# A change to a kernel

A Trainium2 kernel in raw Bass. Each change is traced through the code before it is run; then its result is given, and at the end why.

## The inputs

From the reference program:

~~~python
D_MODEL = 1024
BATCH = 1
SEQ = 256
DEPTH = 2
DEC_BATCH = 8
DEC_SEQ = 4
PAST_LEN = 2048
PAGE_SIZE = 128
N_EVEN = (DEPTH + 1) // 2
N_ODD = DEPTH // 2
CONV_W = 4
EPS = 1e-6
D_RNN = D_MODEL
LRU_BLOCKS = 8
LRU_BW = D_RNN // LRU_BLOCKS
LRU_C = 8.0
D_INNER = 2 * D_MODEL
SSD_HEADDIM = 64
SSD_HEADS = D_INNER // SSD_HEADDIM
SSD_GROUPS = 4
SSD_HPG = SSD_HEADS // SSD_GROUPS
SSD_STATE = 128
SSD_CONV_DIM = D_INNER + 2 * SSD_GROUPS * SSD_STATE
SSD_IN_DIM = D_INNER + SSD_CONV_DIM + SSD_HEADS
SSD_CHUNK = 128
N_MEM = 256
MEM_HEADS = 4
MEM_HD = D_MODEL // MEM_HEADS
D_FF = 2816
N_EXPERTS = 8
TOP_K = 2
D_FF_EXPERT = 3584
kernel_name = 'hybrid_rglru_ssd_memxattn_decode_step'
~~~

The reference program's inputs, by name, type and shape:

~~~text
x_prompt: float32 [1, 256, 1024]
x_sample: float32 [8, 4, 1024]
state_lru_h: float32 [1, 8, 1024]
state_lru_conv: float32 [1, 8, 3, 1024]
state_ssd: float32 [1, 8, 32, 64, 128]
state_ssd_conv: float32 [1, 8, 3, 3072]
cache_mem_k: float32 [2, 8, 256, 4, 256]
cache_mem_v: float32 [2, 8, 256, 4, 256]
mem_prompt: float32 [1, 256, 1024]
norm_mix: float32 [2, 1024]
norm_mem: float32 [2, 1024]
norm_memkv: float32 [2, 1024]
norm_ffn: float32 [2, 1024]
norm_final: float32 [1024]
lru_w_in: float32 [1, 1024, 2048]
lru_conv_w: float32 [1, 4, 1024]
lru_conv_b: float32 [1, 1024]
lru_w_a: float32 [1, 8, 128, 128]
lru_b_a: float32 [1, 1024]
lru_w_x: float32 [1, 8, 128, 128]
lru_b_x: float32 [1, 1024]
lru_lam: float32 [1, 1024]
lru_w_out: float32 [1, 1024, 1024]
ssd_w_in: float32 [1, 1024, 5152]
ssd_conv_w: float32 [1, 4, 3072]
ssd_conv_b: float32 [1, 3072]
ssd_dt_bias: float32 [1, 32]
ssd_a_log: float32 [1, 32]
ssd_d: float32 [1, 32]
ssd_norm_g: float32 [1, 2048]
ssd_w_out: float32 [1, 2048, 1024]
mem_w_q: float32 [2, 1024, 1024]
mem_w_k: float32 [2, 1024, 1024]
mem_w_v: float32 [2, 1024, 1024]
mem_w_o: float32 [2, 1024, 1024]
ffn_w1: float32 [1, 1024, 2816]
ffn_w3: float32 [1, 1024, 2816]
ffn_w2: float32 [1, 2816, 1024]
moe_router: float32 [1, 1024, 8]
moe_w1: float32 [1, 8, 1024, 3584]
moe_w3: float32 [1, 8, 1024, 3584]
moe_w2: float32 [1, 8, 3584, 1024]
~~~

## The kernel

This version passes the check below. Parts that the changes do not touch are left out, as marked.

~~~python
from contextlib import ExitStack
import concourse.bass as bass
from concourse import mybir
F32 = mybir.dt.float32
F32R = mybir.dt.float32r
I32 = mybir.dt.int32
ALU = mybir.AluOpType
ACT = mybir.ActivationFunctionType
AX = mybir.AxisListType
P = 128
D = 1024
KD = D // P
# ... lines 13 to 15 left out
NT = SEQ + NB * TS
TOK = [(0, 128), (128, 128), (256, 32)]
# ... lines 18 to 24 left out
GROUPS = 4
# ... lines 26 to 28 left out
KF = FF // P
NE = 8
ROWS_BLOCKS = 3 * NE + 3
FIRST_BLOCK = (1, NE + 2)
FE = 3584
KFE = FE // P
# ... lines 35 to 38 left out
RAW = 7
HL = 7
CPE = 3 * KFE
PRESPLIT = {3: (0, 1), 4: (2,), 5: (3, 4), 6: (5,)}
NPRE = sum(len(ps) for ps in PRESPLIT.values())
THIRD = (D + 2) // 3
# ... lines 45 to 66 left out
def plan():
# ... lines 68 to 74 left out
    first = memory(0)
# ... lines 76 to 144 left out
PLAN = plan()
# ... lines 146 to 154 left out
    at, free = [], {}
# ... lines 156 to 176 left out
NRING = len(RING)
# ... lines 178 to 180 left out
def build_program(nc, t):
    NEED = []
    for _, _, chunks in PLAN:
# ... lines 184 to 187 left out
    for g, (key, eng, _) in enumerate(PLAN):
# ... lines 189 to 197 left out
    ALL_FULL, ALL_FREED = len(PLAN), freed_n["dve"]
    LAST_OF = {BANK[g]: g for g in range(len(PLAN)) if PLAN[g][1]}
    with ExitStack() as ctx:
        def sem(name):
            return ctx.enter_context(nc.semaphore(name))
        base = -(-nc.sbuf_base // 64) * 64
        arena = nc.alloc_sbuf_tensor("arena", [P, (nc.sbuf_usable_end - base) // 4 - 64], F32)
        def at(name, shape, dtype, offset):
            return nc.alloc_sbuf_tensor_at(name, [P] + shape, dtype, offset=offset, align_bytes=4)
# ... lines 207 to 212 left out
        SLOT = KD * NT * 4
        S = [area + i * SLOT for i in range(11)]
        tail = S[10] + SLOT
# ... lines 216 to 222 left out
        def par(name):
            a, n = SMALL[name]
            return small[:, a:a + n]
        ident, tri, ones = par("ident"), par("tri"), par("ones")
        eps = par("eps")
# ... lines 228 to 335 left out
        unread = at("unread", [1], F32, S[2] + 8192 + 128)
# ... lines 337 to 342 left out
        x_tok = at("x_tok", [3, D], F32, S[1])
# ... lines 344 to 347 left out
        o_g = o_e + 3072 + 1152 + 8192
# ... lines 349 to 353 left out
        ye = at("ye", [D], F32, o_g + 8192 + KFE * 1024)
        y_rows = at("y_rows", [6, D], F32, o_g + 8192)
        o_r = o_g + 8192 + KFE * 1024 + 4096
        lg = at("lg", [3, NE], F32, o_r)
        cmp1 = at("cmp1", [3, NE, NE], F32, o_r + 128)
        cmp2 = at("cmp2", [3, NE, NE], F32, o_r + 896)
        rank = at("rank", [3, NE], F32, o_r + 1664)
        m1 = at("m1", [3, NE], F32, o_r + 1760)
        m2 = at("m2", [3, NE], F32, o_r + 1856)
        v12 = at("v12", [4, 3], F32, o_r + 1952)
        pos = at("pos", [3, NE], F32, o_r + 2048)
        row = at("row", [3, NE], F32, o_r + 2144)
        far = at("far", [2, 3, NE], F32, o_r + 2240)
        msk = at("msk", [3, NE], F32, o_r + 2432)
        own_row = at("own_row", [2, 3], F32, o_r + 2528)
        row_i = at("row_i", [2, 3], I32, o_r + 2592)
        g12 = at("g12", [2, 3], F32, o_r + 2656)
        ss = at("ss", [3], F32, o_r + 2720)
        rms = at("rms", [3], F32, o_r + 2752)
        inv = at("inv", [3], F32, o_r + 2784)
# ... lines 374 to 383 stand in the diff
        x_in = sem("x_in")
        mem_in = [sem(f"mem_in{i}") for i in range(2)]
        warm = sem("warm")
        prev_in = sem("prev_in")
# ... lines 388 to 396 left out
        full = sem("full")
# ... lines 398 to 425 left out
        yh_done = sem("yh_done")
        yl_done = sem("yl_done")
# ... lines 428 to 463 left out
        ysq_done = sem("ysq_done")
        msk_done = sem("msk_done")
        sel_done = sem("sel_done")
        xp_done = sem("xp_done")
# ... lines 468 to 473 stand in the diff
        row_done = sem("row_done")
        rows_out = sem("rows_out")
        rows_back = [sem(f"rows_back{m}") for m in range(3)]
        sum_done = sem("sum_done")
        ss_done = sem("ss_done")
        rms_done = sem("rms_done")
        class Pass:
            def __init__(self, c):
                def s(name):
                    return sem(f"{name}_{c}")
# ... lines 484 to 495 left out
                self.gl = s("e_gl")
                self.ye = s("e_ye")
                self.y_out = s("e_y_out")
                self.y_free = s("e_y_free")
# ... lines 500 to 505 stand in the diff
        for j in range(KD):
            for c in range(-(-KF * j // 8) - (1 if KF * j % 8 else 0), -(-KF * (j + 1) // 8)):
                CHUNK_GROUP[NEED[KEY["f2", 0]] - -(-KF // 8) + c] = KEY["f2", j]
        for l in range(2):
# ... lines 510 to 570 left out
        def _(sp):
            sp.dma_start(memx_g[:, 0:MEM_HALF], t["mem"][:, 0:MEM_HALF]).then_inc(mem_in[0], 16)
            def keys_home(l):
                if l == 0:
                    sp.wait_ge(full, KEY["v", 1, 1, 1] + 1)
                    sp.wait_ge(y_done, KD)
                else:
                    sp.wait_ge(y_done, KD + GROUPS)
                    sp.wait_ge(full, KEY["state", 1, GROUPS - 1] + 1)
                first = NEED[KEY["s scores", l, 0]] - 2
                for k in range(first, first + HOMES):
                    sp.dma_start(landing_place(k), t["stream"][k, :, :]).then_inc(landing(k)[0], 16)
            for i in range(NSTAT):
                kind, n = PLACE[i]
                if TAKER[i] == KEY["xbc", SOON_AT]:
                    sp.wait_ge(full, KEY["f2", KD - 1] + 1)
# ... lines 587 to 593 left out
                if kind == "split":
                    sp.wait_ge(full, CHUNK_GROUP[CHUNK_OF[SPLIT_BEFORE[i]]] + 1)
                elif n >= RAW:
# ... lines 597 to 599 left out
                    else:
                        sp.wait_ge(full, TAKER[before] + 1)
# ... lines 602 to 610 left out
            def experts(c):
                s = PASSES[c]
                with sp.Fori(0, VIRTUAL[c][1] // NE) as turn:
                    with sp.Fori(0, NE) as e:
                        for p in range(CPE):
                            src = t["experts"][bass.ds(e * CPE + p, 1), :, :].rearrange("a p n -> p (a n)")
                            sp.wait_ge(s.lo, turn * (NE * CPE) + e * CPE + p + 1)
# ... lines 618 to 627 left out
        def _(act):
# ... lines 629 to 669 left out
            def token_rows(first, last):
                for i in range(first, last):
                    rows, m, cols = TOK[i % 3][1], i % 3, i // 3 * 512
# ... lines 673 to 863 left out
            def gates(c0, n):
                for c in range(c0, c0 + n):
                    b = ready(("z", c), NT)
                    for i in range(SOON):
                        if 1152 * (c + 1) > 18432 - 4096 * (i + 1):
                            act.wait_ge(full, KEY["y off", i // 2] + 1)
# ... lines 870 to 872 left out
            act.activation(dec[:, :, :], dec[:, :, :], ACT.Exp).then_inc(dec_done, 1)
            act.activation(cdec[:, :], last_dec[:, :], ACT.Exp).then_inc(dec_done, 1)
            act.activation(dec4[:, :], dec4[:, :], ACT.Exp)
            act.activation(ea4[:, :], acs4[:, :], ACT.Exp)
            act.activation(mt4[:, :], mt4[:, :], ACT.Exp).then_inc(ex_done, 1)
            b = ready("s decay", NB * HEADS)
            act.wait_ge(silu_done, NXBC)
            act.activation(sdec[:, :], b, ACT.Exp).then_inc(act_freed, 1)
            gates(0, 1)
            b = ready(("bt", 2), P)
            act.activation(bt4[:, :], b, ACT.Copy).then_inc(act_freed, 1)
            act.wait_ge(zero_done, 3)
            act.activation(own(cm, GROUPS), by_sequence(bc[:, 4:8, SEQ:NT]), ACT.Copy).then_inc(sh_done, 1)
            gates(1, 3)
            def send(b):
                hi_upto(AHEAD[KEY["s state", b, GROUPS - 1]])
                for half in range(2):
                    k = 2 * (b % 2) + half
                    act.wait_ge(sn_done, 4 * b + 2 * half + 2)
                    act.dma_start(t["out_ssd_s"][b, half], s_new[k][:, :]).then_inc(state_out[k], 16)
# ... lines 893 to 897 left out
            for tt, (c0, n) in enumerate(TOK[:2]):
                b = ready(("bt", tt), rows=n)
                act.activation(bt[0:n, :], b, ACT.Copy).then_inc(act_freed, 1)
                def state_part(hb):
# ... lines 902 to 904 left out
                    act.activation(eb[:, :], b, ACT.Exp).then_inc(act_freed, 1)
# ... lines 906 to 909 left out
                for hb in range(8):
                    k = tt * 8 + hb
                    b = ready(("ab", tt, hb), 4 * n, n)
                    if k >= 4:
                        act.wait_ge(full, KEY["y", (k - 4) // 8, (k - 4) % 8] + 1)
# ... lines 915 to 922 left out
                if tt == 0:
                    for g in range(GROUPS):
                        b = ready(("state", 0, g))
                        act.activation(s_a[:, g * 512:(g + 1) * 512], b, ACT.Copy).then_inc(act_freed, 1)
# ... lines 927 to 929 left out
            act.activation(grt[:, :], b, ACT.Sqrt, bias=eps[:, 0:1], scale=GROUPS / DI).then_inc(act_freed, 1)
            for g in range(GROUPS):
                act.wait_ge(y_done, KD + g + 1)
                act.activation(y_hi[:, 4 * g:4 * g + 4, :], y[:, 4 * g:4 * g + 4, :], ACT.Copy) \
                    .then_inc(yh_done, 1)
# ... lines 935 to 945 left out
            def experts(c):
                s = PASSES[c]
                def hi(e, p):
                    slot = (NRING + p) % RAW
                    first = 16 * ((NRING + p) // RAW) if c == 0 else REST_USES + 16 * (p // RAW)
                    act.wait_ge(s.landed[slot], e * (16 * CPE // RAW) + first + 16)
                    act.wait_ge(s.used, e * CPE + p + 1)
                    act.activation(w_hi[:, (NSPLIT + p) % HL, :], raw[:, slot, :], ACT.Copy) \
                        .then_inc(s.hi, 1)
                nv = VIRTUAL[c][1]
                def rows_hi(done):
                    for half in range(2):
                        act.wait_ge(s.gather, done + half + 1)
                        act.activation(xe_hi[:, half * 512:half * 512 + 512], ps[:, half, :], ACT.Copy) \
# ... lines 960 to 968 stand in the diff
                            hi(e, done)
                            done += 1
                    ahead(HL - 1)
                    act.wait_ge(s.used, e * CPE + HL)
                    act.wait_ge(s.y_free, e + 1)
# ... lines 974 to 979 stand in the diff
                        if f >= 1:
                            ahead(8 * f + 4 + HL)
                            act.wait_ge(s.turn, e * FB + f)
                            act.activation(gt_hi[:, 4 * f - 4:4 * f, :], ps[:, 4, :], ACT.Copy) \
                                .then_inc(s.gh, 1)
                    ahead(8 * FB + 2 + HL - 1)
                    act.wait_ge(s.turn, e * FB + FB)
                    act.activation(gt_hi[:, 4 * FB - 4:4 * FB, :], ps[:, 4, :], ACT.Copy).then_inc(s.gh, 1)
                    ahead(8 * FB + 16 + HL - 1)
# ... lines 989 to 1007 stand in the diff
                act.activation(rms[0:n, m:m + 1], ss[0:n, m:m + 1], ACT.Sqrt, bias=eps[0:n, 0:1], scale=1.0 / D) \
                    .then_inc(rms_done, 1)
            for m, (c0, n) in enumerate(TOK):
                act.wait_ge(fin_done, m + 1)
                act.dma_start(t["out_x"][c0:c0 + n, :], y_rows[0:n, 2 * m + 1, :]).then_inc(x_out, 16)
            act.wait_ge(x_out, 48)
        @block.vector
        def _(dve):
            ptr, steps = [0], [0]
            def lo_upto(n):
                while ptr[0] < min(n, NSPLIT):
# ... lines 1019 to 1021 left out
                    dve.tensor_tensor(w_lo[:, o % HL, :], landing_place(k),
                                      w_hi[:, o % HL, :].bitcast(F32), ALU.subtract).then_inc(lo_done, 1)
# ... lines 1024 to 1028 left out
            def ready(key, n=512, rows=P):
                g = KEY[key]
                lo_upto(behind(g))
                dve.wait_ge(full, g + 1)
# ... lines 1033 to 1036 left out
            def link(ins):
                steps[0] += 1
                ins.then_inc(chain, 1)
                dve.wait_ge(chain, steps[0])
            def lo_half(dst, src, hi, done):
                dve.tensor_tensor(dst, src, hi.bitcast(F32), ALU.subtract).then_inc(done, 1)
            def scaled_lo(lo, src, gain, hi, j, count):
                dve.wait_ge(hh_done, count)
                dve.scalar_tensor_tensor(lo[:, j, :], src[:, j, :], gain[:, j:j + 1], hi[:, j, :].bitcast(F32),
                                         ALU.mult, ALU.subtract).then_inc(hl_done, 1)
            def inverse(n):
                link(dve.reciprocal(rs[:, :], rt[:, :]))
                dve.engine_nop().then_inc(rs_done, 1)
            def low_rows(i):
                n, m, cols = TOK[i % 3][1], i % 3, i // 3 * 512
# ... lines 1052 to 1054 left out
            def residual(key, gain, count=None):
                for j in range(KD):
                    b = ready(key + (j,), NT)
                    dve.tensor_tensor(x[:, j, :], x[:, j, :], b, ALU.add).then_inc(dve_freed, 1)
                    if gain is not None and j:
                        scaled_lo(h_lo, x, gain, h_hi, j - 1, count + j)
                    if (key, j) == (("mem out", 1), 1):
                        lo_upto(NSPLIT)
                        dve.wait_ge(lo_done, NSPLIT)
                        dve.engine_nop().then_inc(PASSES[0].lo, RAW)
                    for p in PRESPLIT.get(j, ()) if key == ("mem out", 1) else ():
                        dve.wait_ge(PASSES[0].hi, p + 1)
                        dve.tensor_tensor(w_lo[:, (NSPLIT + p) % HL, :], raw[:, (NRING + p) % RAW, :],
                                          w_hi[:, (NSPLIT + p) % HL, :].bitcast(F32), ALU.subtract) \
                            .then_inc(PASSES[0].lo, 1)
# ... lines 1070 to 1076 left out
            def softplus(z, n, turn):
                dve.scalar_tensor_tensor(sp[:, 0, 0:n], z, -1.0, z, ALU.mult, ALU.max).then_inc(sp_abs, 1)
                dve.wait_ge(sp_exp, turn)
                dve.tensor_scalar(sp[:, 2, 0:n], sp[:, 1, 0:n], 1.0, None, ALU.add).then_inc(sp_sum, 1)
# ... lines 1081 to 1090 left out
            def conv_tile(out, src, tmp, w, done):
# ... lines 1092 to 1098 left out
                dve.scalar_tensor_tensor(out[:, SEQ:NT].rearrange("p (b w) -> p b w", w=TS),
                                         samples(src[:, PS0:PADW], TS + CW - 1, k, TS), w[:, k:k + 1],
                                         samples(tmp[:, PS0:PADW], TS + CW - 1, 0, TS),
                                         ALU.mult, ALU.add).then_inc(done, 1)
# ... lines 1103 to 1112 left out
            dve.engine_nop().then_inc(rs_done, 1)
            def key_tile(l, j, ahead=None):
                g = KEY["k", l, j]
                lo_upto(behind(g) if ahead is None else ahead)
                dve.wait_ge(full, g + 1)
# ... lines 1118 to 1382 left out
            for tt, (c0, n) in enumerate(TOK[:2]):
# ... lines 1384 to 1387 left out
                dve.tensor_tensor(cbm[0:n, 0:4 * n].rearrange("p (g l) -> p g l", g=4),
                                  b.rearrange("p (g l) -> p g l", g=4),
                                  mask.unsqueeze(1).broadcast_to([n, 4, n]), ALU.mult).then_inc(cbm_done, 1)
                dve.engine_nop().then_inc(dve_freed, 1)
# ... lines 1392 to 1396 left out
                def mix(hb):
# ... lines 1398 to 1404 left out
                    if tt == 1:
                        act_read(("state ab", hb))
                        if hb:
                            dve.wait_ge(full, KEY["y", 1, hb - 1] + 1)
# ... lines 1409 to 1432 left out
            for g in range(GROUPS + 1):
                if g < GROUPS:
# ... lines 1435 to 1440 left out
                    dve.engine_nop().then_inc(dve_freed, 1)
                if g:
                    tiles = slice(4 * g - 4, 4 * g)
                    dve.wait_ge(yh_done, KD + g)
# ... lines 1445 to 1448 left out
            for g in range(GROUPS):
                b = ready(("state", 1, g))
                dve.tensor_tensor(s_b[:, g * 512:(g + 1) * 512], s_a[:, g * 512:(g + 1) * 512], b,
                                  ALU.add).then_inc(sb_done, 1)
                dve.engine_nop().then_inc(dve_freed, 1)
# ... lines 1454 to 1470 left out
            dve.engine_nop().then_inc(dve_freed, 1)
# ... lines 1472 to 1481 left out
            dve.tensor_tensor(msk[:, :, :], m1[:, :, :], m2[:, :, :], ALU.add).then_inc(msk_done, 1)
# ... lines 1483 to 1488 left out
            dve.tensor_tensor(xt_lo[:, :, 0:2], columns, xt_hi[:, :, 0:2].bitcast(F32), ALU.subtract) \
                .then_inc(sel_done, 1)
            low_rows(3)
            b = ready("pos", 3 * NE)
            link(dve.tensor_copy(pos[:, :, :].rearrange("p a m -> p (a m)"), b))
            dve.engine_nop().then_inc(dve_freed, 1)
            for m, (_, n) in enumerate(TOK):
                dve.scalar_tensor_tensor(sel0[0:n, m, :], par("iota")[0:n, :], pos[0:n, m, 0:1],
                                         msk[0:n, m, 0:1].broadcast_to([n, P]), ALU.is_equal, ALU.mult) \
                    .then_inc(sel_done, 1)
            for i in (4, 5):
                low_rows(i).then_inc(sel_done, 1)
# ... lines 1501 to 1512 stand in the diff
                off = first - (THIRD * third - 2)
                dve.wait_ge(full, ALL_FULL + third + 1)
                if third == 0:
# ... lines 1516 to 1521 stand in the diff
                dve.tensor_scalar(far[:, 0, :, :], pos[:, :, :], P - 0.5, float(NE * P), ALU.is_gt, ALU.mult)
                link(dve.tensor_scalar(far[:, 1, :, :], pos[:, :, :], 2 * P - 0.5, float((NE - 1) * P),
                                       ALU.is_gt, ALU.mult))
                link(dve.tensor_tensor(row[:, :, :], row[:, :, :], far[:, 0, :, :], ALU.add))
                link(dve.tensor_tensor(row[:, :, :], row[:, :, :], far[:, 1, :, :], ALU.add))
                dve.tensor_tensor(far[:, 0, :, :], m1[:, :, :], row[:, :, :], ALU.mult)
                link(dve.tensor_tensor(far[:, 1, :, :], m2[:, :, :], row[:, :, :], ALU.mult))
                link(dve.tensor_reduce(own_row[:, :, :], far[:, :, :, :], AX.X, ALU.add))
                dve.tensor_copy(row_i[:, :, :], own_row[:, :, :]).then_inc(row_done, 1)
                dve.tensor_copy(cmax_i[:, :], cmax[:, :]).then_inc(cnt_done, 1)
            def normed_rows(m):
                n = TOK[m][1]
                dve.scalar_tensor_tensor(htok[0:n, m, :], x_tok[0:n, m, :], rs_tok[0:n, m:m + 1], g_ffn_row[0:n, :],
                                         ALU.mult, ALU.mult).then_inc(dve_freed, 1)
            def gate_weights():
# ... lines 1537 to 1543 stand in the diff
                def lo(e, p):
                    dve.wait_ge(s.hi, e * CPE + p + 1)
                    dve.tensor_tensor(w_lo[:, (NSPLIT + p) % HL, :], raw[:, (NRING + p) % RAW, :],
                                      w_hi[:, (NSPLIT + p) % HL, :].bitcast(F32), ALU.subtract) \
                        .then_inc(s.lo, 1)
                v0, nv = VIRTUAL[c]
                if c:
                    dve.engine_nop().then_inc(s.lo, RAW)
                dve.engine_nop().then_inc(s.g, 2)
                dve.engine_nop().then_inc(s.gl, 1)
                dve.engine_nop().then_inc(s.y_free, 1)
                def rows_lo(done):
                    for half in range(2):
                        cols = slice(half * 512, half * 512 + 512)
                        dve.wait_ge(s.xh, done + half + 1)
                        lo_half(xe_lo[:, cols], ps[:, half, :], xe_hi[:, cols], s.xl)
                rows_lo(0)
                def expert(e, done, between=()):
                    def ahead(n):
                        nonlocal done
                        while done < min(n, CPE):
                            lo(e, done)
                            done += 1
                    def turned(f):
                        dve.wait_ge(s.gh, e * FB + f + 1)
                        lo_half(gt_lo[:, 4 * f:4 * f + 4, :], ps[:, 4, :].rearrange("p (a m) -> p a m", a=4),
                                gt_hi[:, 4 * f:4 * f + 4, :], s.gl)
                    for other in between:
                        ahead(done + 1)
                        other()
                    for f in range(FB):
                        if f >= 1:
                            ahead(8 * f + 4 + HL - 1)
                            turned(f - 1)
                        ahead(8 * f + 8 + HL - 1)
                        dve.wait_ge(s.used, e * CPE + 8 * f + 8 + HL)
                        dve.wait_ge(s.silu, e * FB + f + 1)
                        dve.tensor_tensor(ge[:, f % 2, :], sil[:, f % 2, :], ps[:, 2 + f % 2, :], ALU.mult) \
                            .then_inc(s.g, 1)
                    ahead(8 * FB + 2 + HL - 1)
                    turned(FB - 1)
                    ahead(8 * FB + 16 + HL - 1)
                    rows_lo(2 * e + 2)
# ... lines 1587 to 1608 stand in the diff
                link(dve.reciprocal(inv[0:n, m:m + 1], rms[0:n, m:m + 1]))
                dve.scalar_tensor_tensor(y_rows[0:n, 2 * m + 1, :], x_tok[0:n, m, :], inv[0:n, m:m + 1],
                                         g_row[0:n, :], ALU.mult, ALU.mult).then_inc(fin_done, 1)
        @block.tensor
        def _(pe):
            opened, used = [0], [0]
            def claim(key, n=512, rows=P):
# ... lines 1616 to 1626 left out
            def close(ins):
                ins.then_inc(full, 1)
# ... lines 1629 to 1796 left out
            def rows_of_x(first, last):
                for i in range(first, last):
                    c0, n = TOK[i % 3]
# ... lines 1800 to 1810 left out
            first = NEED[KEY["f2", 0]] - -(-KF // 8)
# ... lines 1812 to 1857 left out
            def token_major(tt):
                c0, n = TOK[tt]
# ... lines 1860 to 1919 left out
            for tt, (c0, n) in enumerate(TOK[:2]):
# ... lines 1921 to 1950 left out
                for hb in range(10):
# ... lines 1952 to 1962 left out
                    if tt == 1:
                        if hb == 0:
                            pe.wait_ge(act_freed, FREED[KEY["state", 0, GROUPS - 1]][1])
# ... lines 1966 to 1992 left out
            for g in range(GROUPS):
                pe.wait_ge(yl_done, KD + g + 1)
                for j in range(2):
                    for k in range(4 * g, 4 * g + 4):
                        hi, lo = weights(k0 + 2 * j + k // 8)
                        cols = slice(k % 8 * P, (k % 8 + 1) * P)
# ... lines 1999 to 2020 left out
            def keep_clock(out, times):
                pe.wait_ge(PASSES[0].lo, RAW + 1)
# ... lines 2023 to 2040 left out
            def experts(c):
                s = PASSES[c]
                def rows_of(first, last):
                    for j in range(first, last):
                        a = pe.transpose(ps[:, j // 4, (j % 4) * P:(j % 4 + 1) * P], xs[:, j * P:(j + 1) * P], ident)
                    if last % 4 == 0:
                        a.then_inc(s.gather, 1)
                def gather(e):
                    pe.wait_ge(s.rows, 16 * e + 16 * c)
                    rows_of(0, 4)
# ... lines 2051 to 2058 stand in the diff
                    for third in range(3):
                        settled(5 + third)
                        cols = slice(THIRD * third, THIRD * (third + 1))
                        for m, (_, n) in enumerate(TOK):
                            if third == 0:
                                pe.wait_ge(sel_done, m + 2)
                            elif m:
                                pe.wait_ge(sel_done, m + 4)
                            a = pe.matmul(ps[:, 5 + third, 0:THIRD], sel0[0:n, m, :], xt_hi[0:n, m, cols],
                                          start=(m == 0), stop=False)
                            if third == 0 and m == 0:
                                a.then_inc(s.used, HL)
                            a = pe.matmul(ps[:, 5 + third, 0:THIRD], sel0[0:n, m, :], xt_lo[0:n, m, cols],
                                          start=False, stop=(m == 2))
                        a.then_inc(full, 1)
# ... lines 2074 to 2077 left out
                    pe.wait_ge(dve_freed, ALL_FREED + 2)
                    rows_of(2, 4)
                    rows_of(4, 5)
                    pe.wait_ge(dve_freed, ALL_FREED + 3)
# ... lines 2082 to 2087 stand in the diff
                        for c4 in range(4):
                            p = 8 * f + 4 * which + c4
                            k = (NSPLIT + p) % HL
                            if p in (0, 2):
                                pe.wait_ge(s.xl, 2 * e + p // 2 + 1)
                            pe.wait_ge(s.lo, e * CPE + p + 1 + RAW)
                            for kk in range(2):
                                ka, w = 2 * c4 + kk, slice(kk * 512, (kk + 1) * 512)
                                a = mm3(out, xe_hi[:, ka * P:(ka + 1) * P], xe_lo[:, ka * P:(ka + 1) * P],
                                        w_hi[:, k, w], w_lo[:, k, w], ka == 0, ka == KD - 1)
                            a.then_inc(s.used, 1)
# ... lines 2099 to 2110 left out
                    pe.wait_ge(s.ye, e + 1)
                    for kt_ in range(KFE):
# ... lines 2113 to 2119 left out
                        pe.wait_ge(s.lo, e * CPE + p + 1 + RAW)
                        for nb in range(2):
                            w = slice(nb * 512, (nb + 1) * 512)
                            a = mm3(ps[:, 5 + nb, :], gt_hi[:, kt_, :], gt_lo[:, kt_, :], w_hi[:, k, w], w_lo[:, k, w],
                                    kt_ == 0, kt_ == KFE - 1)
# ... lines 2125 to 2135 stand in the diff
            def add_squares(i, sq):
                n = sq.shape[-1]
                for j in range(1, KD):
                    pool.wait_ge(sq_done, KD * (i + 1) + j + 1)
# ... lines 2140 to 2146 left out
            pool.wait_ge(full, KEY["mem norm"] + 1)
# ... lines 2148 to 2176 left out
            def zero_attention(l):
                pool.wait_ge(full, KEY["norm", 3 * l + 1] + 1)
                pool.memset(qm[:, :], 0.0).then_inc(zero_done, 1)
                pool.wait_ge(full, KEY["q", l, KD - 1] + 1)
                pool.memset(pm[:, :, :], 0.0).then_inc(zero_done, 1)
            pool.wait_ge(y_done, KD)
            pool.wait_ge(full, KEY["v", 1, 1, 1] + 1)
# ... lines 2184 to 2189 left out
            pool.wait_ge(full, KEY["mem out", 0, KD - 1] + 1)
# ... lines 2191 to 2213 left out
            pool.wait_ge(full, KEY["dt"] + 1)
# ... lines 2215 to 2219 left out
            def decayed(b):
                for half in range(2):
# ... lines 2222 to 2225 left out
                    pool.tensor_tensor(s_new[k][:, :].rearrange("p (h f) -> p h f", f=64),
                                       landing_place(i).rearrange("p (h f) -> p h f", f=64),
                                       sdec[:, b * HEADS + 16 * half:b * HEADS + 16 * half + 16]
                                       .unsqueeze(2).broadcast_to([P, 16, 64]), ALU.mult).then_inc(sn_dec, 1)
            for b in range(NB):
                decayed(b)
            for tt, (_, n) in enumerate(TOK[:2]):
                pool.wait_ge(xt_done, 4 * (tt + 1))
                pool.wait_ge(dec_done, 1)
                if tt:
                    pool.wait_ge(full, KEY["state", tt - 1, GROUPS - 1] + 1)
# ... lines 2237 to 2240 left out
                if tt == 1:
                    pool.wait_ge(dec_done, 2)
                    pool.wait_ge(full, KEY["y", 1, 7] + 1)
# ... lines 2244 to 2247 left out
            pool.wait_ge(sb_done, GROUPS)
# ... lines 2249 to 2253 left out
            pool.wait_ge(full, KEY["ssd out", KD - 1] + 1)
# ... lines 2255 to 2260 left out
            pool.wait_ge(row_done, 1)
            for m, (_, n) in enumerate(TOK):
                pool.wait_ge(dve_freed, ALL_FREED + 3 + m + 1)
                for k in range(2):
                    pool.indirect_dma_start(x_rows, bass.IndirectOffsetOnAxis(row_i[0:n, k, m:m + 1], 0),
                                            htok[0:n, m, :], None).then_inc(rows_out, 16)
            pool.wait_ge(rows_out, 96)
            def experts(c):
                s = PASSES[c]
# ... lines 2270 to 2275 stand in the diff
                    after = t["x_rows"][bass.ds(e + (first + 1), 1), :, :].rearrange("a p n -> p (a n)")
                    pool.dma_start(xs[:, :], after).then_inc(s.rows, 16)
                    pool.wait_ge(s.ye, e + 1)
                    before = t["y_rows"][bass.ds(e + (first - 1), 1), :, :].rearrange("a p n -> p (a n)")
# ... lines 2280 to 2303 stand in the diff
    s = np.zeros((P, NSMALL), np.float32)
    def put(name, v):
        at, n = SMALL[name]
        v = np.asarray(v)
# ... lines 2308 to 2351 left out
def stream_inputs(np, a):
# ... lines 2353 to 2356 left out
    def flat(w):
        w = columns(w)
        n, _, k = w.shape
        w = w.reshape(n, P, k // P, P).transpose(0, 2, 1, 3).reshape(-1, 8, P, P)
        return w.transpose(0, 2, 1, 3).reshape(-1, P, CH)
    def rows(w):
# ... lines 2363 to 2373 left out
    parts = memory(0) + [columns(a["lru_w_in"][0])]
# ... lines 2375 to 2442 left out
~~~

## The check

Each version is built for the chip and then run in the instruction-level simulator with its race detector on. The run must end, and the outputs must be finite and agree with the reference within bounds. A version can fail by a data race, a semaphore race, a deadlock, NaN or inf, wrong values, a read of memory that it has not written, or a refusal by the build. The simulator fills memory that was never written with NaN and refuses most reads of bytes that still belong to an earlier tile. The race detector takes semaphore waits and drains, with what follows from them, as order. Queue order serves between TensorE's matmuls and transposes, except in the row-tile case below; on another engine it does not order a compute instruction's write after an earlier compute instruction's read, whatever the distance. It also counts as data races, when nothing orders them, two engines on one PSUM bank and 32-partition quadrant, reads included; two matmuls from different row tiles of one tiling mode into one bank and quadrant; and two Pool instructions in which different Q7 cores both read or both write the same 16 partitions, the cores being counted from each operand's start partition. A wait on an engine's compute instruction covers its earlier compute instructions. Most reads of SBUF or PSUM bytes last written under another tensor's name are refused, padding included.

## Change 1, to the kernel above

~~~diff
--- before.py
+++ after.py
@@ -374,10 +374,24 @@
         rms_tok = at("rms_tok", [3], F32, o_r + 2816)
         rs_tok = at("rs_tok", [3], F32, o_r + 2848)
         sel0 = at("sel0", [3, P], F32R, o_g)
+        sel7 = at("sel7", [3, P], F32, o_g + 4096)
+        sel_t = at("sel_t", [NT], F32R, tail)
+        ye_hi = at("ye_hi", [D], F32R, o_g)
+        ye_lo = at("ye_lo", [D], F32R, o_g + 4096)
+        made_0 = at("made_0", [3, D], F32, S[3])
+        made_1 = at("made_1", [2, D], F32, S[0])
+        made_2 = at("made_2", [D], F32, S[3] + 69632)
+        made = [[made_0[:, m, :] for m in range(3)], [made_1[:, 0, :], made_1[:, 1, :], made_2[:, :]]]
+        known = [at(f"known{i}", [2, 3], F32, o_r + 3104 + 32 * i) for i in range(2)]
+        g_part = [at(f"g_part{i}", [2, 3], F32, o_r + 3168 + 32 * i) for i in range(2)]
+        row_f = [at(f"row_f{i}", [2, 3], F32, o_r + 3232 + 32 * i) for i in range(2)]
+        row_part = [at(f"row_part{i}", [2, 3], I32, o_r + 3296 + 32 * i) for i in range(2)]
+        g7_parts = at("g7_parts", [2, 3], F32, o_r + 3360)
+        g7 = at("g7", [3], F32, o_r + 3392)
         rs_slot = at("rs_slot", [1], F32, o_r + 2880)
         cmax = at("cmax", [1], F32, o_r + 3008)
         cmax_i = at("cmax_i", [1], I32, o_r + 3072)
-        assert o_r + 3104 <= S[3] + 69632 and S[3] + 69632 + 4 * D <= tail
+        assert o_r + 3424 <= S[3] + 69632 and S[3] + 69632 + 4 * D <= tail
         assert S[2] + 7168 >= S[1] + 16 * D
         ps = ctx.enter_context(nc.psum_tensor("ps", [P, 8, 512], F32))
         small_in = sem("small_in")
@@ -468,6 +482,7 @@
         xpe_done = sem("xpe_done")
         cnt_done = sem("cnt_done")
         fin_done = sem("fin_done")
+        x_tok_done = sem("x_tok_done")
         zeros_set = sem("zeros_set")
         rows_zero = sem("rows_zero")
         g_in = sem("g_in")
@@ -500,6 +515,10 @@
         PASSES = [Pass(c) for c in range(2)]
         REST_USES = 16 * sum(place == ("split", 0) for place in PLACE)
         VIRTUAL = [(0, NE), (NE, 2 * NE)]
+        LAST_EARLY, FIRST_LATE = NE * P - 0.5, FIRST_BLOCK[1] * P - 0.5
+        Y_DONE = KD + GROUPS
+        HALVES = [(0, 0), (1, 0), (0, 1), (1, 1), (2, 0), (2, 1)]
+        HALF_BANK = {(0, 0): 0, (0, 1): 1, (1, 0): 2, (1, 1): 3, (2, 0): 4, (2, 1): 7}
         block = ctx.enter_context(nc.Block())
         STATE_CHUNK = [NEED[KEY["y off", i // 2]] - 2 + i % 2 for i in range(2 * NB)]
         CHUNK_GROUP = list(TAKER)
@@ -960,9 +979,9 @@
                             .then_inc(s.xh, 1)
                 rows_hi(0)
                 if c == 0:
-                    act.wait_ge(xp_done, 1)
-                    act.activation(v12[:, 3, :], v12[:, 2, :], ACT.Exp).then_inc(xpe_done, 1)
-                def expert(e, done):
+                    act.wait_ge(full, ALL_FULL + 4)
+                    act.activation(sel_t[:, :], ps[:, 4, 0:NT], ACT.Copy).then_inc(x_tok_done, 1)
+                def expert(e, done, between=False):
                     def ahead(n):
                         nonlocal done
                         while done < min(n, CPE):
@@ -974,6 +993,9 @@
                     act.activation(ye[:, :], ps[:, 5:7, :], ACT.Copy).then_inc(s.ye, 1)
                     for f in range(FB):
                         ahead(8 * f + 4 + HL - 1)
+                        if between and f == 0:
+                            act.wait_ge(xp_done, 1)
+                            act.activation(v12[:, 3, :], v12[:, 2, :], ACT.Exp).then_inc(xpe_done, 1)
                         act.wait_ge(s.used, e * CPE + 8 * f + 4 + HL)
                         act.wait_ge(s.g, e * FB + f + 1)
                         act.activation(sil[:, f % 2, :], ps[:, f % 2, :], ACT.Silu).then_inc(s.silu, 1)
@@ -989,19 +1011,26 @@
                     rows_hi(2 * e + 2)
                     ahead(CPE)
                 if c == 0:
-                    expert(0, NPRE)
+                    expert(0, NPRE, True)
                 with act.Fori(1 - c, nv) as e:
                     expert(e, 0)
-                act.wait_ge(s.used, nv * CPE + HL)
-                act.wait_ge(s.y_free, nv + 1)
-                act.activation(ye[:, :], ps[:, 5:7, :], ACT.Copy).then_inc(s.ye, 1)
+                if c:
+                    act.wait_ge(s.used, nv * CPE + HL)
+                    act.wait_ge(s.y_free, nv + 1)
+                    act.activation(ye[:, :], ps[:, 5:7, :], ACT.Copy).then_inc(s.ye, 1)
             experts(0)
             over = overflow(act)
+            act.activation(unread[:, :], eps[:, 0:1], ACT.Sqrt)
+            act.wait_ge(PASSES[0].used, NE * CPE + HL)
+            for half in range(2):
+                act.activation(ye_hi[:, half * 512:half * 512 + 512], ps[:, 5 + half, :], ACT.Copy) \
+                    .then_inc(yh_done, 1)
             with act.If(over > P):
                 experts(1)
+                act.wait_ge(sum_done, 12)
                 act.nop()
             for m, (c0, n) in enumerate(TOK):
-                act.wait_ge(sum_done, m + 1)
+                act.wait_ge(sum_done, (4, 4, 6)[m])
                 act.activation(y_rows[0:n, 2 * m, :], x_tok[0:n, m, :], ACT.Square,
                                accum_out=ss[0:n, m:m + 1]).then_inc(ss_done, 1)
                 act.wait_ge(ss_done, m + 1)
@@ -1501,12 +1530,10 @@
             b = ready("cnt", NE)
             link(dve.tensor_reduce(cmax[:, :], b, AX.X, ALU.max))
             dve.engine_nop().then_inc(dve_freed, 1)
-            dve.tensor_tensor(cmp1[:, :, 0, :], m1[:, :, :], lg[:, :, :], ALU.mult)
-            link(dve.tensor_tensor(cmp1[:, :, 1, :], m2[:, :, :], lg[:, :, :], ALU.mult))
-            dve.tensor_reduce(v12[:, 0, :], cmp1[:, :, 0, :], AX.X, ALU.add)
-            link(dve.tensor_reduce(v12[:, 1, :], cmp1[:, :, 1, :], AX.X, ALU.add))
-            link(dve.tensor_tensor(v12[:, 2, :], v12[:, 1, :], v12[:, 0, :], ALU.subtract))
-            dve.tensor_tensor(v12[:, 2, :], v12[:, 2, :], rs_tok[:, :], ALU.mult).then_inc(xp_done, 1)
+            for m, (_, n) in enumerate(TOK):
+                dve.scalar_tensor_tensor(sel7[0:n, m, :], par("iota")[0:n, :], pos[0:n, m, NE - 1:NE],
+                                         msk[0:n, m, NE - 1:NE].broadcast_to([n, P]), ALU.is_equal, ALU.mult) \
+                    .then_inc(sel_done, 1)
             dve.wait_ge(g_in, 32)
             for third in range(3):
                 first, last = max(0, THIRD * third - 2), THIRD * (third + 1) - 2
@@ -1516,6 +1543,13 @@
                     link(dve.tensor_copy(rs_slot[:, :], ps[:, 5, 0:1]))
                 dve.scalar_tensor_tensor(xs[:, first:last], ps[:, 5 + third, off:THIRD], rs_slot[:, 0:1],
                                          g_ffn_row[:, first:last], ALU.mult, ALU.mult).then_inc(dve_freed, 1)
+            def two_logits():
+                dve.tensor_tensor(cmp1[:, :, 0, :], m1[:, :, :], lg[:, :, :], ALU.mult)
+                link(dve.tensor_tensor(cmp1[:, :, 1, :], m2[:, :, :], lg[:, :, :], ALU.mult))
+                dve.tensor_reduce(v12[:, 0, :], cmp1[:, :, 0, :], AX.X, ALU.add)
+                link(dve.tensor_reduce(v12[:, 1, :], cmp1[:, :, 1, :], AX.X, ALU.add))
+                link(dve.tensor_tensor(v12[:, 2, :], v12[:, 1, :], v12[:, 0, :], ALU.subtract))
+                dve.tensor_tensor(v12[:, 2, :], v12[:, 2, :], rs_tok[:, :], ALU.mult).then_inc(xp_done, 1)
             def own_rows():
                 dve.tensor_tensor(row[:, :, :], pos[:, :, :], par("ebase").unsqueeze(1).broadcast_to([P, 3, NE]),
                                   ALU.add)
@@ -1537,7 +1571,28 @@
                 dve.wait_ge(xpe_done, 1)
                 link(dve.tensor_scalar(v12[:, 0, :], v12[:, 3, :], 1.0, None, ALU.add))
                 link(dve.reciprocal(g12[:, 0, :], v12[:, 0, :]))
-                dve.tensor_tensor(g12[:, 1, :], g12[:, 0, :], v12[:, 3, :], ALU.mult)
+                link(dve.tensor_tensor(g12[:, 1, :], g12[:, 0, :], v12[:, 3, :], ALU.mult))
+            def parts():
+                dve.tensor_tensor(g7_parts[:, 0, :], m1[:, :, NE - 1], g12[:, 0, :], ALU.mult)
+                link(dve.tensor_tensor(g7_parts[:, 1, :], m2[:, :, NE - 1], g12[:, 1, :], ALU.mult))
+                dve.tensor_tensor(g7[:, :], g7_parts[:, 0, :], g7_parts[:, 1, :], ALU.add)
+                dve.tensor_scalar(known[0][:, :, :], own_row[:, :, :], LAST_EARLY, None, ALU.is_lt)
+                link(dve.tensor_scalar(known[1][:, :, :], own_row[:, :, :], FIRST_LATE, None, ALU.is_gt))
+                for i in range(2):
+                    dve.tensor_tensor(g_part[i][:, :, :], g12[:, :, :], known[i][:, :, :], ALU.mult)
+                    link(dve.scalar_tensor_tensor(row_f[i][:, :, :], own_row[:, :, :], 1.0 - 2 * P, known[i][:, :, :],
+                                                  ALU.add, ALU.mult))
+                    dve.tensor_scalar(row_part[i][:, :, :], row_f[i][:, :, :], 2.0 * P - 1, None, ALU.add) \
+                        .then_inc(row_done, 1)
+            def add_rows(i, done):
+                for m, (_, n) in enumerate(TOK):
+                    dve.wait_ge(rows_back[m], 32 * (i + 1))
+                    for k in range(2):
+                        a = dve.scalar_tensor_tensor(x_tok[0:n, m, :], made[k][m][0:n, :], g_part[i][0:n, k, m:m + 1],
+                                                     x_tok[0:n, m, :], ALU.mult, ALU.add)
+                        link(a)
+                        if done:
+                            dve.engine_nop().then_inc(sum_done, 1)
             def experts(c):
                 s = PASSES[c]
                 links = [0]
@@ -1587,22 +1642,26 @@
                     ahead(CPE)
                 if c == 0:
                     dve.wait_ge(act_freed, FREED[KEY["ht", 5]][1])
-                    expert(0, NPRE, [own_rows] + [lambda m=m: normed_rows(m) for m in range(3)] + [gate_weights])
+                    expert(0, NPRE, [two_logits, own_rows] + [lambda m=m: normed_rows(m) for m in range(3)]
+                           + [gate_weights, parts])
                 with dve.Fori(1 - c, nv) as e:
                     expert(e, 0)
             experts(0)
             over = overflow(dve)
+            add_rows(0, False)
+            for half in range(2):
+                cols = slice(half * 512, half * 512 + 512)
+                dve.wait_ge(yh_done, Y_DONE + half + 1)
+                lo_half(ye_lo[:, cols], ps[:, 5 + half, :], ye_hi[:, cols], yl_done)
+            for i, (m, half) in enumerate(HALVES):
+                n, cols = TOK[m][1], slice(half * 512, half * 512 + 512)
+                dve.wait_ge(full, ALL_FULL + 4 + i + 1)
+                dve.scalar_tensor_tensor(x_tok[0:n, m, cols], ps[0:n, HALF_BANK[m, half], :], g7[0:n, m:m + 1],
+                                         x_tok[0:n, m, cols], ALU.mult, ALU.add).then_inc(sum_done, 1)
             with dve.If(over > P):
                 experts(1)
+                add_rows(1, True)
                 dve.nop()
-            for m, (_, n) in enumerate(TOK):
-                dve.wait_ge(rows_back[m], 32)
-                for k in range(2):
-                    a = dve.scalar_tensor_tensor(x_tok[0:n, m, :], y_rows[0:n, 2 * m + k, :], g12[0:n, k, m:m + 1],
-                                                 x_tok[0:n, m, :], ALU.mult, ALU.add)
-                    if k == 0:
-                        link(a)
-                a.then_inc(sum_done, 1)
             dve.wait_ge(g_in, 32)
             for m, (_, n) in enumerate(TOK):
                 dve.wait_ge(rms_done, m + 1)
@@ -2051,8 +2110,7 @@
                     rows_of(4, 8)
                 nv = VIRTUAL[c][1]
                 if c:
-                    pe.wait_ge(PASSES[0].ye, VIRTUAL[0][1] + 1)
-                    pe.wait_ge(PASSES[0].xl, 2 * (VIRTUAL[0][1] + 1))
+                    pe.wait_ge(sum_done, 6)
                     pe.matmul(ps[:, 5, 0:P], ident, ident, start=True, stop=True).then_inc(s.used, HL)
                     gather(0)
                 else:
@@ -2082,6 +2140,10 @@
                     rows_of(5, 8)
                     for b in (2, 3, 4):
                         settled(b)
+                    pe.wait_ge(sel_done, 9)
+                    for m, (c0, n) in enumerate(TOK):
+                        a = pe.transpose(ps[:, 4, c0:c0 + n], sel7[0:n, m, :], ident[0:n, 0:n])
+                    a.then_inc(full, 1)
                 with pe.Fori(0, nv) as e:
                     def up(f, which):
                         out = ps[:, 2 * which + f % 2, :]
@@ -2125,11 +2187,19 @@
                         a.then_inc(s.used, 1)
             experts(0)
             over = overflow(pe)
+            pe.wait_ge(x_tok_done, 1)
+            pe.wait_ge(PASSES[0].xl, 2 * (VIRTUAL[0][1] + 1))
+            for m, half in HALVES:
+                c0, n = TOK[m]
+                cols = slice(half * 512, half * 512 + 512)
+                pe.wait_ge(yl_done, Y_DONE + half + 1)
+                out = ps[0:n, HALF_BANK[m, half], :]
+                pe.matmul(out, sel_t[:, c0:c0 + n], ye_hi[:, cols], start=True, stop=False)
+                pe.matmul(out, sel_t[:, c0:c0 + n], ye_lo[:, cols], start=False, stop=True).then_inc(full, 1)
             with pe.If(over > P):
                 experts(1)
                 pe.wait_ge(PASSES[1].xl, 2 * (VIRTUAL[1][1] + 1))
                 pe.nop()
-            pe.wait_ge(PASSES[0].xl, 2 * (VIRTUAL[0][1] + 1))
             pe.nop()
         @block.gpsimd
         def _(pool):
@@ -2270,6 +2340,7 @@
                 nv, first = VIRTUAL[c][1], FIRST_BLOCK[c]
                 if c:
                     pool.wait_ge(PASSES[0].gather, 2 * (VIRTUAL[0][1] + 1))
+                    pool.wait_ge(sum_done, 6)
                     pool.dma_start(xs[:, :], t["x_rows"][first, :, :]).then_inc(s.rows, 16)
                 with pool.Fori(0, nv) as e:
                     pool.wait_ge(s.gather, 2 * e + 2)
@@ -2280,24 +2351,25 @@
                     pool.dma_start(before, ye[:, :]).then_inc(s.y_out, 16)
                     pool.wait_ge(s.y_out, 16 * e + 16)
                     pool.sem_inc(s.y_free, 1)
-                pool.wait_ge(s.ye, nv + 1)
-                pool.dma_start(t["y_rows"][first + nv - 1, :, :], ye[:, :]).then_inc(s.y_out, 16)
-                pool.wait_ge(s.y_out, 16 * (nv + 1))
-            def bring_back(blocks):
-                made = t["y_rows"][0:blocks, :, :].rearrange("v p d -> (v p) d")
+                if c:
+                    pool.wait_ge(s.ye, nv + 1)
+                    pool.dma_start(t["y_rows"][first + nv - 1, :, :], ye[:, :]).then_inc(s.y_out, 16)
+                    pool.wait_ge(s.y_out, 16 * (nv + 1))
+            def bring_back(i, blocks):
+                rows = t["y_rows"][0:blocks, :, :].rearrange("v p d -> (v p) d")
                 for m, (_, n) in enumerate(TOK):
                     for k in range(2):
-                        pool.indirect_dma_start(y_rows[0:n, 2 * m + k, :], None, made,
-                                                bass.IndirectOffsetOnAxis(row_i[0:n, k, m:m + 1], 0)) \
+                        pool.indirect_dma_start(made[k][m][0:n, :], None, rows,
+                                                bass.IndirectOffsetOnAxis(row_part[i][0:n, k, m:m + 1], 0)) \
                             .then_inc(rows_back[m], 16)
             experts(0)
+            pool.wait_ge(row_done, 3)
+            bring_back(0, NE)
             over = overflow(pool)
             with pool.If(over > P):
                 experts(1)
-                bring_back(ROWS_BLOCKS - 1)
-                pool.nop()
-            with pool.Else():
-                bring_back(FIRST_BLOCK[1] - 1)
+                pool.wait_ge(sum_done, 6)
+                bring_back(1, ROWS_BLOCKS - 1)
                 pool.nop()
             pool.nop()
 def small_inputs(np, a):
~~~

### Trace

1. Hunks in order.
 - Buffers: `sel7`, `sel_t`, `ye_hi`, `ye_lo`, `made_0..2`, and small tiles from `o_r + 3104`.
 - Semaphore `x_tok_done`, plus the constants and `HALF_BANK`.
 - ACT: copies bank 4 to `sel_t`, moves the Exp into expert 0, makes the last `ye` copy pass 1 only, writes `ye_hi`, and has new `sum_done` counts.
 - DVE: `sel7`, `two_logits`, `parts`, `add_rows`, `ye_lo`, and six half-row adds.
 - PE: transposes into bank 4, and a final scatter into banks 0, 1, 2, 3, 4, 7.
 - Pool: `bring_back(i, blocks)` with `row_part`, and new `sum_done` waits.

2. Small space. `known` takes 3104..3160, `g_part` 3168..3224, `row_f` 3232..3288, `row_part` 3296..3352, `g7_parts` 3360..3384 and `g7` 3392..3404. All lie below 3424 and after `cmax_i` (3072..3076). `SLOT` is 8·288·4 = 9216, so `tail` is S[3] + 73728 and `made_2` (4096 bytes at 69632) ends exactly there. `made_1` is 8192 of S[0]'s 9216. The new asserted end is `o_r + 3424`.

3. Are row numbers consistent with the blocks? In pass 0 (`first` 1), iteration e writes the previous expert's `ye` to block e, so iterations 1..7 store experts 0..6 in blocks 1..7. Expert 7 would have been block 8, rows 1024..1151. `LAST_EARLY` 1023.5 keeps experts 0..6. `FIRST_LATE` is 10·128 − 0.5 = 1279.5. With expert e's first block at e+1, as those stores imply, `far` adds 8·128 at position 128, giving block 10+e; at 256 it gives 18+e. Expert 7's first 128 positions fall in neither part and come from the scatter. Nothing is counted twice.

4. Does an unknown row read junk? `row_f` is 0 there, and `row_part` is 2·128 − 1 = 255, the last row of block 1, stored at iteration 1. It is inside `y_rows[0:NE]` and has gate 0. For known rows (own − 255) + 255 is exact in fp32. The dependent steps `known`, `row_f`, `g7_parts` and `g12` each have a `link` before the read. The closing `.then_inc(row_done, 1)` twice, after `own_rows`, makes 3, which Pool awaits.

5. `sel7` counting. The printed `sel_done` increments are 1 for columns, 3 for `sel0` and 2 for low rows: 6. Three more make 9, matching `pe.wait_ge(sel_done, 9)`. The transposes write columns 0..127, 128..255 and 256..287 of bank 4 after `settled(4)`, fp32 in and out. `full` becomes ALL_FULL + 4, and ACT waits for that.
 Could a later transposed `ge` overwrite bank 4 before ACT reads it? `ge` needs `s.silu`, and ACT issues silu after the `sel_t` copy; DVE's wait on silu covers the copy. `sel0` and `sel7` are read before those bytes take expert data, through the same chain.

6. Could moving the Exp deadlock? DVE starts with done = 6. `two_logits` runs after chunk 6, `own_rows` after 7, the normed rows after 8, 9, 10, `gate_weights` after 11, `parts` after 12. ACT reaches chunk 9 by `ahead(10)`, then waits for `xp_done`, which `two_logits` already supplied. Chunks 10, 11, 12 come after silu 0, which needs 4 + HL uses. Hi of chunk 12 needs 13 uses, i.e. chunks 0..5, whose lo halves precede. The ordinary path already asks for chunk 13 before `ge` 0. No cycle.

7. Last `ye`. ACT waits `used` ≥ NE·CPE + HL, so PE has finished its last expert accumulation into banks 5 and 6. ACT copies bank 5, then 6; DVE reads each after `yh_done` Y_DONE + half + 1. While ACT reads bank 6, DVE reads bank 5. Y_DONE = 12 agrees with the waits KD + g and `yl_done` KD + g + 1. PE's last use follows every read of old `sil`/`ge` data under `ye_hi` and `ye_lo`.

8. Scatter banks. PE waits `xl` ≥ 18, which covers both readers of banks 0 and 1, and DVE's earlier reads of 2, 3, 4, 7; ACT's `gt_hi` reads precede its `xh`, on which that `xl` depends. Six pairs have six different banks, so start flags do not interfere. The Trainium skill's PSUM page says a first matmul clears bits for a bank and the quadrants it writes; here one group per bank is open. `sel_t` is 0/1, so hi plus lo returns the full value. DVE takes one PSUM input each time. `full` reaches ALL_FULL + 10, as the DVE waits ask.

9. Sums. After six adds, m = 0 is complete at 3, m = 1 at 4, m = 2 at 6; ACT waits 4, 4, 6. `add_rows(0)` links each in-place accumulation. With overflow, 6 more nops reach 12, awaited by ACT inside its branch. `rows_back[m]` gets two DMAs of 16 per part: 32, then 64, the full counts the DMA page of the Trainium skill requires.

10. Removed waits. Pass 1's first `ye` write no longer follows a pass 0 final wait. PE's `s.used` increment by HL now waits `sum_done` 6, which follows `rows_back`, which follows Pool's `y_out` waits. The old DMA from `ye` is over. Bank 5's readers are also covered. Pool's pass 1 stores to `y_rows` DRAM follow the same count, so the first gathers have finished reading.

11. Who held the `made` bytes? The owners of S[0], S[3], S[3] + 69632 and `tail` are on omitted lines. Pool's gather starts after `row_done` 3, after all eight `y_out` counts and after `rows_out` 96, so normalisation reads, `g_ffn_row` reads in `normed_rows` and the scatter from `htok` are finished. A buffer used later, such as `xs` in the last dummy gather or `g_row` at the end, would collide if placed there; no printed line places either.
 DVE reads `made` only after the DMA wrote those n rows under that name. `y_rows` in SBUF is now written by ACT and DVE only, after PE's reads of `gt` have ended.

12. The forecast is a pass. The riskiest new access is `bring_back(0, NE)` into the reused `made` areas. Its order is closed by `pool.wait_ge(row_done, 3)` with the `y_out` and `rows_back` waits; the unseen placement of `xs` and `g_row` leaves some risk of a race.

Verdict before the run: it passes the check (chance of passing: 75 in 100).

### Result

The version deadlocked.

~~~text
DeadlockException: Deadlock detected!
simulate(): machine quiescent with 10 timeline(s) still parked — deadlock:
  Core 0: DVE waits for an instruction of its own.
  The program has branches, so an instruction said to be still to come may never run.
  Core 0: DVE is stuck at I-8700 (TensorScalarPtr, kernel.py:1669): chain (Sem137) is 179 and must be >= 185. DVE I-8702 (Reciprocal, kernel.py:1668) would add 1, but comes 1 instruction after this wait, on the same engine; 1 more instruction would add to it.
  Core 0: PE is stuck at I-17905 (EventSemaphore): barrier_Pool_Activation_PE_DVE_SP_release (Sem97) is 0 and must be >= 1. PL I-17912 (EventSemaphore) would add 4, but comes 1 instruction after I-17911, where PL is stuck.
  Core 0: PL is stuck at I-17911 (EventSemaphore): barrier_Pool_Activation_PE_DVE_SP_gather (Sem96) is 2 and must be >= 4. ACT I-17902 (Drain, just after kernel.py:1041) would add 1, but comes 4 instructions after I-5469, where ACT is stuck; 1 more instruction would add to it.
  Core 0: SP is stuck at I-17909 (EventSemaphore): barrier_Pool_Activation_PE_DVE_SP_release (Sem97) is 0
~~~

## Trying a fix

DVE is stuck because `chain` is 179 and must be >= 185. `link` raises the Python counter `steps[0]` when the code is built, but its increment of `chain` happens only when the instruction runs. `add_rows(1, True)`, which the change put inside `dve.If(over > P)`, links six adds. With the branch not taken, the counter is six ahead: from 178, the first `reciprocal` makes `chain` 179, while its wait asks 178 + 6 + 1 = 185. ACT, Pool, PE and SP are stuck behind it; the message is cut at SP. A repair must order the branch's adds without touching `steps`. `sum_done` is 6 before the branch and must be 12 after it, so the adds can carry and await it themselves. No other printed `link` stands in a branch.

~~~diff
--- before.py
+++ after.py
@@ -1591,7 +1591,9 @@
                         a = dve.scalar_tensor_tensor(x_tok[0:n, m, :], made[k][m][0:n, :], g_part[i][0:n, k, m:m + 1],
                                                      x_tok[0:n, m, :], ALU.mult, ALU.add)
-                        link(a)
                         if done:
-                            dve.engine_nop().then_inc(sum_done, 1)
+                            a.then_inc(sum_done, 1)
+                            dve.wait_ge(sum_done, 6 + 2 * m + k + 1)
+                        else:
+                            link(a)
             def experts(c):
                 s = PASSES[c]
~~~

The counter now grows only with links that always run, so the first `reciprocal` asks 179 and gets it. In the branch the six adds raise `sum_done` to 7 through 12, each awaited before the next, and ACT still finds 12. These increments come after the six that PE, Pool and ACT count, so they should make no semaphore race. The remaining risk is a race or a stale-name read in the reused areas, on omitted lines, that the deadlock hid. Chance of passing: 77 in 100.

The patched version passed the check.

The run confirms that DVE passes the final waits with the branch skipped; the patched version was not run on a chip. The patch cures the fault: `link(a)` stays for part 0, and in the branch each add is still awaited before the next, now through `sum_done`. It also drops the six `engine_nop`s, whose increments of `sum_done` the adds now carry. The try says that a repair must leave `steps` alone, which asks too much: an `Else` that raised `chain` by six would also make the waits after the branch fit. The deadlock's counts are those of a skipped branch, so the order inside it likely stays untested.

## Why change 1 failed

A count raised while the program is built fits the semaphore only if every path that can run raises the semaphore by the amount counted. The rule follows from the printed `link`: `steps[0] += 1`, `ins.then_inc(chain, 1)`, `dve.wait_ge(chain, steps[0])`. Before the change the row sums and their `link(a)` stood after the `If`, so they always ran.

A chip would hang too when the branch is skipped: the Trainium skill's page on debugging hangs names unsatisfiable semaphore waits as a cause.

The trace in hindsight. Step 9 missed the fault, though its counts hold. It recorded that "`add_rows(0)` links each in-place accumulation" and counted `sum_done` to 12 for the overflow case, but never counted `chain`, nor ran the case without overflow past the branch. A linked call inside `dve.If` raises the counts that the waits after it ask for. The first later use, `link(dve.reciprocal(inv...`, was printed.

Step 6 closed "No cycle" soundly, but for the first expert only. Step 7 says PE's last use follows reads of old `sil`/`ge` data "under" `ye_hi` and `ye_lo`; no printed line places `sil` or `ge` at that address. Step 12 named the `made` gathers as the riskiest access and left the skipped branch out; the patched version passed with those gathers unchanged.

To carry over. When code that uses a build-time semaphore counter moves into a runtime branch, count that semaphore for the path that skips the branch, up to the next wait on it.
